# A change to a kernel

A Trainium2 kernel in Tile. Each change is traced through the code before it is run; then its result is given, and at the end why.

## The inputs

From the reference program:

~~~python
D_MODEL = 1024
BATCH = 1
SEQ = 1024
DEPTH = 2
N_META = 16
MIX_WIDTH = D_MODEL
DIFF_WIDTH = MIX_WIDTH // 2
FOX_WIDTH = MIX_WIDTH - DIFF_WIDTH
DIFF_QK_DIM = 64
DIFF_V_DIM = 2 * DIFF_QK_DIM
DIFF_HEADS = DIFF_WIDTH // DIFF_V_DIM
FOX_HEAD_DIM = 64
FOX_HEADS = FOX_WIDTH // FOX_HEAD_DIM
ROPE_THETA = 10000.0
Q_BLOCK = 128
NORM_EPS = 1e-6
SPLITS = (DIFF_HEADS * 2 * DIFF_QK_DIM, DIFF_HEADS * 2 * DIFF_QK_DIM, DIFF_WIDTH, DIFF_WIDTH,
          FOX_WIDTH, FOX_WIDTH, FOX_WIDTH, FOX_WIDTH, FOX_HEADS)
PROJ_WIDTH = sum(SPLITS)
kernel_name = 'hymba_diff_fox_hybrid'
_drawn_inputs = setup_inputs
def setup_inputs(seed: int = 0) -> dict:
    key = jax.random.key(seed)
    ks = jax.random.split(key, 14)
    f32 = jnp.float32
    x = jax.random.normal(ks[0], (BATCH, SEQ, D_MODEL), f32)
    meta_tokens = jax.random.normal(ks[1], (N_META, D_MODEL), f32)
    norm_g = 1.0 + 0.02 * jax.random.normal(ks[2], (DEPTH, D_MODEL), f32)
    w_in = jax.random.normal(ks[3], (DEPTH, D_MODEL, PROJ_WIDTH), f32) * D_MODEL ** -0.5
    b_forget = (jnp.linspace(1.0, 6.0, FOX_HEADS, dtype=f32)[None, :]
                + 0.1 * jax.random.normal(ks[4], (DEPTH, FOX_HEADS), f32))
    lam_q1 = 0.1 * jax.random.normal(ks[5], (DEPTH, DIFF_QK_DIM), f32)
    lam_k1 = 0.1 * jax.random.normal(ks[6], (DEPTH, DIFF_QK_DIM), f32)
    lam_q2 = 0.1 * jax.random.normal(ks[7], (DEPTH, DIFF_QK_DIM), f32)
    lam_k2 = 0.1 * jax.random.normal(ks[8], (DEPTH, DIFF_QK_DIM), f32)
    subln_g = 1.0 + 0.02 * jax.random.normal(ks[9], (DEPTH, DIFF_WIDTH), f32)
    w_out = jax.random.normal(ks[10], (DEPTH, MIX_WIDTH, D_MODEL), f32) * MIX_WIDTH ** -0.5
    final_g = 1.0 + 0.02 * jax.random.normal(ks[11], (D_MODEL,), f32)
    return {'x': x, 'meta_tokens': meta_tokens, 'norm_g': norm_g, 'w_in': w_in,
            'b_forget': b_forget, 'lam_q1': lam_q1, 'lam_k1': lam_k1, 'lam_q2': lam_q2,
            'lam_k2': lam_k2, 'subln_g': subln_g, 'w_out': w_out, 'final_g': final_g}
def setup_inputs(seed=0):
    import zlib
    import numpy as np
    out = dict(_drawn_inputs(seed))
    spreads = {}
    factors = {'norm_g': 2.963, 'subln_g': 6.469, 'final_g': 2.827}
    for name, (base, spread) in spreads.items():
        noise = np.random.default_rng([zlib.crc32(name.encode()), seed]).standard_normal(out[name].shape)
        drawn = base * np.exp(spread * noise) if base else spread * noise
        out[name] = __import__('jax').numpy.asarray(drawn.astype(out[name].dtype))
    for name, factor in factors.items():
        out[name] = (out[name] * factor).astype(out[name].dtype)
    return out
~~~

## The kernel

This version passes the check below. Lines that stand in the diff are not repeated here, as marked.

~~~python
import math
from contextlib import ExitStack
import numpy as np
import concourse.bass as bass
import concourse.tile as tile
from concourse import mybir
from concourse.masks import make_identity
from concourse.mybir import AxisListType as AX
from concourse._compat import with_exitstack
F32 = mybir.dt.float32
F32R = mybir.dt.float32r
BF16 = mybir.dt.bfloat16
I32 = mybir.dt.int32
AF = mybir.ActivationFunctionType
ALU = mybir.AluOpType
P = 128
NM = 16
SEQ = 1024
L = NM + SEQ
D = 1024
KT = D // P
NB = SEQ // P
# ... lines 23 to 30 stand in the diff
def hybrid_kernel(ctx: ExitStack, tc: tile.TileContext, x, meta, norm_g, w_in, b_forget,
                  lam_q1, lam_k1, lam_q2, lam_k2, subln_g, w_out, final_g, cos_t, sin_t, out):
    nc = tc.nc
    PS = bass.MemoryType.PSUM
    x2 = x[0]
    out2 = out[0]
# ... lines 37 to 43 stand in the diff
    dr = ctx.enter_context(tc.tile_pool(name="dr", bufs=1, space=bass.MemoryType.DRAM))
    ps_j = ctx.enter_context(tc.tile_pool(name="ps_j", bufs=2, space=PS))
    ps_s = ctx.enter_context(tc.tile_pool(name="ps_s", bufs=3, space=PS))
    ps_t = ctx.enter_context(tc.tile_pool(name="ps_t", bufs=2, space=PS))
    ps_o = ctx.enter_context(tc.tile_pool(name="ps_o", bufs=1, space=PS))
    def f32(ap):
        return ap.bitcast(F32) if ap.dtype == F32R else ap
    def dma(dst, src):
        nc.sync.dma_start(out=f32(dst), in_=f32(src))
    def pj(nm="pj"):
        return ps_j.tile([P, 512], F32, name=nm, tag="pj")
    def pss():
        return ps_s.tile([P, 512], F32, name="pss")
    def pt():
        return ps_t.tile([P, 512], F32, name="pt")
    def po():
        return ps_o.tile([P, 512], F32, name="po")
    def st(name):
        return big.tile([P, L], F32, name=name, tag="st", bufs=ST)
    def et(name):
        return big.tile([P, L], F32, name=name, tag="e", bufs=4)
    def q2t(name, dt=F32R):
        return big.tile([P, L], dt, name=name, tag="q2", bufs=2)
    ident = const.tile([P, P], F32, name="ident")
    make_identity(nc, ident)
    identb = const.tile([P, P], BF16, name="identb")
    make_identity(nc, identb)
    mask = const.tile([P, P], BF16, name="mask")
    nc.gpsimd.memset(mask, 0.0)
    nc.gpsimd.affine_select(out=mask, in_=mask, compare_op=ALU.is_ge, fill=NEG, base=0,
                            pattern=[[-1, P]], channel_multiplier=1)
    ones = const.tile([P, P], F32, name="ones")
    nc.vector.memset(ones, 1.0)
    epst = const.tile([P, 1], F32, name="epst")
    nc.vector.memset(epst, EPS)
    rawm_d = const.tile([P, 96], F32, name="rawm_d")
    nc.vector.memset(rawm_d, 0.0)
    nlam = const.tile([P, DEPTH], F32, name="nlam")
    gsc = const.tile([P, DEPTH, 4], F32, name="gsc")
    bft = const.tile([8, DEPTH], F32, name="bft")
    dma(bft, b_forget.rearrange("l h -> h l"))
    dma(gsc, subln_g.rearrange("l (h p) -> p l h", p=P))
    lamv = big.tile([P, 4, DEPTH, 64], F32, name="lamv", tag="st", bufs=ST)
    for i, v in enumerate((lam_q1, lam_k1, lam_q2, lam_k2)):
        dma(lamv[:, i], bcast_rows(v, P))
    lamp = big.tile([P, 2, DEPTH, 64], F32, name="lamp", tag="st", bufs=ST)
    nc.vector.tensor_tensor(out=lamp, in0=lamv[:, 0::2], in1=lamv[:, 1::2], op=ALU.mult)
    lams = const.tile([P, 2, DEPTH], F32, name="lams")
    nc.vector.tensor_reduce(out=lams, in_=lamp, axis=AX.X, op=ALU.add)
    nc.scalar.activation(lams, lams, AF.Exp)
    nc.vector.tensor_tensor(out=nlam, in0=lams[:, 1], in1=lams[:, 0], op=ALU.subtract)
    for l in range(DEPTH):
        li = 0.8 - 0.6 * math.exp(-0.3 * l)
        nc.vector.tensor_scalar(out=nlam[:, l:l + 1], in0=nlam[:, l:l + 1], scalar1=-li, scalar2=None, op0=ALU.add)
        nc.vector.tensor_scalar(out=gsc[:, l], in0=gsc[:, l], scalar1=0.5 * (1.0 - li), scalar2=None, op0=ALU.mult)
    XTh = const.tile([P, KT, L], F32R, name="XTh")
    XTl = const.tile([P, KT, L], F32R, name="XTl")
    h1 = dr.tile([L, D], F32, name="h1")
    ms = [dr.tile([P, L], F32, name=f"ms{j}") for j in range(8)]
    augq = dr.tile([8, 4, L], F32, name="augq")
    augk = dr.tile([8, 4, L], F32, name="augk")
    onesr = big.tile([8, L], F32R, name="onesr", tag="st", bufs=ST)
    nc.vector.tensor_copy(onesr[:, 0:512], ones[0:8, 0:1].broadcast_to([8, 512]))
    nc.vector.tensor_copy(onesr[:, 512:L], ones[0:8, 0:1].broadcast_to([8, L - 512]))
    for r in (0, 1):
        dma(augq[:, r], onesr)
        dma(augk[:, 2 + r], onesr)
    def blk(b):
        return (0, NM) if b == 0 else (NM + P * (b - 1), P)
    def rsqrt(dst, v, n, m, tmp):
        iy = dst[:n, :m].bitcast(I32)
        nc.vector.tensor_scalar(out=iy, in0=v[:n, :m].bitcast(I32), scalar1=1, scalar2=None,
                                op0=ALU.logical_shift_right)
        nc.vector.tensor_scalar(out=iy, in0=iy, scalar1=-1.0, scalar2=1597463007.0, op0=ALU.mult, op1=ALU.add)
        for _ in range(3):
            nc.vector.scalar_tensor_tensor(out=tmp[:n, :m], in0=dst[:n, :m], scalar=-0.5, in1=dst[:n, :m],
                                           op0=ALU.mult, op1=ALU.mult)
            nc.vector.tensor_tensor(out=tmp[:n, :m], in0=tmp[:n, :m], in1=v[:n, :m], op=ALU.mult)
            nc.vector.scalar_tensor_tensor(out=dst[:n, :m], in0=tmp[:n, :m], scalar=1.5, in1=dst[:n, :m],
                                           op0=ALU.add, op1=ALU.mult)
    def rms_rows(hb, n, gb, dst):
        ss = sm.tile([P, 8], F32, name="ss", tag="ss", bufs=4)
        nc.scalar.activation(dst[:n], hb[:n], AF.Square, accum_out=ss[:n, 0:1])
        nc.vector.tensor_scalar(out=ss[:n, 1:2], in0=ss[:n, 0:1], scalar1=1.0 / D, scalar2=EPS,
                                op0=ALU.mult, op1=ALU.add)
        rsqrt(ss[:, 2:3], ss[:, 1:2], n, 1, ss[:, 3:4])
        nc.vector.scalar_tensor_tensor(out=dst[:n], in0=hb[:n], scalar=ss[:n, 2:3], in1=gb[:n],
                                       op0=ALU.mult, op1=ALU.mult)
    def build_u(b, hb, gb):
        t0, n = blk(b)
        u = st("u")
        rms_rows(hb, n, gb, u[:, :D])
        for a in range(2):
            ps = pt()
            psv = ps[:, :4 * n].rearrange("p (k t) -> p k t", k=4)
            for k in range(4):
                nc.tensor.transpose(psv[:, k], u[:n, (4 * a + k) * P:(4 * a + k + 1) * P], ident[:n, :n])
            hv = XTh[:, 4 * a:4 * a + 4, t0:t0 + n]
            nc.scalar.copy(hv, psv)
            nc.vector.tensor_tensor(out=XTl[:, 4 * a:4 * a + 4, t0:t0 + n], in0=psv,
                                    in1=hv.bitcast(F32), op=ALU.subtract)
# ... lines 145 to 186 stand in the diff
            A.append(a)
            B.append(b)
        xl = st("xl")
        e = st("fe")
        for t0, n in CH_ALL:
            ps = pj()
# ... lines 193 to 199 stand in the diff
            nc.vector.scalar_tensor_tensor(out=xl[0:8, t0:t0 + n], in0=ps[0:8, :n], scalar=bft[:, l:l + 1],
                                           in1=e[0:8, t0:t0 + n], op0=ALU.add, op1=ALU.add)
            yield 16 * n / 2370.0
        X, E = xl[0:8], e[0:8]
        t = st("ft")[0:8]
        ln = st("fln")[0:8]
        nc.scalar.activation(E, X, AF.Abs)
        nc.scalar.activation(E, E, AF.Exp, scale=-1.0)
        nc.vector.tensor_scalar(out=t, in0=E, scalar1=1.0, scalar2=None, op0=ALU.add)
        nc.scalar.activation(ln, t, AF.Ln)
        nc.vector.tensor_scalar(out=t, in0=t, scalar1=-1.0, scalar2=None, op0=ALU.add)
        nc.vector.tensor_tensor(out=E, in0=E, in1=t, op=ALU.subtract)
        nc.scalar.activation(t, ln, AF.Exp, scale=-1.0)
        nc.vector.tensor_tensor(out=E, in0=E, in1=t, op=ALU.mult)
        nc.vector.tensor_tensor(out=E, in0=E, in1=ln, op=ALU.add)
        nc.vector.scalar_tensor_tensor(out=X, in0=X, scalar=0.0, in1=E, op0=ALU.min, op1=ALU.subtract)
        nc.vector.memset(t, 1.0)
        nc.vector.tensor_tensor_scan(out=ln, data0=t, data1=X, initial=0.0, op0=ALU.mult, op1=ALU.add)
        ch = st("ch")[0:8].bitcast(F32R)
        cl = st("cl")[0:8].bitcast(F32R)
        nc.vector.tensor_copy(ch, ln)
        nc.vector.tensor_tensor(out=cl, in0=ln, in1=ch.bitcast(F32), op=ALU.subtract)
        dma(augq[:, 2], ch)
        dma(augq[:, 3], cl)
        nh = st("nh")[0:8].bitcast(F32R)
        nl = st("nl")[0:8].bitcast(F32R)
        nc.vector.tensor_scalar(out=nh, in0=ch.bitcast(F32), scalar1=-1.0, scalar2=None, op0=ALU.mult)
        nc.vector.tensor_scalar(out=nl, in0=cl.bitcast(F32), scalar1=-1.0, scalar2=None, op0=ALU.mult)
        dma(augk[:, 0], nh)
        dma(augk[:, 1], nl)
        yield 0.0
    class Unit:
        pass
    def unit_cols(j):
        base = (128 * j) if j < 4 else (2048 + 128 * (j - 4))
        return base, base + 512, base + 1024, base + 1536
    def unit_proj(l, j, U, tabs):
        diff = j < 4
        cq, ck, cv, _ = unit_cols(j)
        tq = 0 if l == 0 else NM
        ch_q = CH_ALL if l == 0 else CH_REAL
        U.diff, U.j, U.l, U.tq = diff, j, l, tq
        lowhalf, tophalf = slice(0, 64), slice(64, 128)
        halves = (lowhalf, tophalf)
        def project(col, chunks, t_lo, scale, split):
            if not diff:
                def ev(ps, t0, n):
                    split(ps, 0, scale, t0, n)
                yield from proj(l, col, chunks, ev)
                return
            raw = st("raw")
            def ev(ps, t0, n):
                nc.scalar.activation(raw[:, t0:t0 + n], ps[:, :n], AF.Copy, scale=scale)
            yield from proj(l, col, chunks, ev)
            sw = st("sw")
            for a, b in ((0, 32), (32, 0), (64, 96), (96, 64)):
                dma(sw[a:a + 32, t_lo:], raw[b:b + 32, t_lo:])
            nc.vector.tensor_tensor(out=raw[:, t_lo:], in0=raw[:, t_lo:], in1=tabs[0][:, t_lo:], op=ALU.mult)
            nc.gpsimd.tensor_tensor(out=sw[:, t_lo:], in0=sw[:, t_lo:], in1=tabs[1][:, t_lo:], op=ALU.mult)
            nc.vector.tensor_tensor(out=raw[:, t_lo:], in0=raw[:, t_lo:], in1=sw[:, t_lo:], op=ALU.add)
            split(raw, t_lo, 1.0, t_lo, L - t_lo)
        def sub(dst, src, scale, hi):
            if scale == 1.0:
                nc.vector.tensor_tensor(out=dst, in0=src, in1=hi.bitcast(F32), op=ALU.subtract)
            else:
                nc.vector.scalar_tensor_tensor(out=dst, in0=src, scalar=scale, in1=hi.bitcast(F32),
                                               op0=ALU.mult, op1=ALU.subtract)
        def hi_part(dst, src, scale):
            if scale == 1.0:
# ... lines 269 to 358 stand in the diff
        if W <= 512:
            chs = [(0, W)]
        elif W <= 1024:
            chs = [(0, W // 2), (W // 2, W // 2)]
        else:
# ... lines 364 to 378 stand in the diff
            nc.vector.tensor_reduce(out=s[:, c:c + 1], in_=ps[:, :n], axis=AX.X, op=ALU.max, negate=True)
            pts.append((ps, c0, n))
        nch = len(chs)
        if nch > 1:
            nc.vector.tensor_reduce(out=s[:, 0:1], in_=s[:, 0:nch], axis=AX.X, op=ALU.min)
        for c, (ps, c0, n) in enumerate(pts):
            nc.scalar.activation(E[:, c0:c0 + n], ps[:, :n], AF.Exp, bias=s[:, 0:1], accum_out=s[:, 4 + c:5 + c])
        if nch > 1:
            nc.vector.tensor_reduce(out=s[:, 4:5], in_=s[:, 4:4 + nch], axis=AX.X, op=ALU.add)
        nc.vector.reciprocal(out=s[:, 7:8], in_=s[:, 4:5])
        return E, s[:, 7:8], W
    def probs(U, hd, i):
        if U.diff:
            E1, r1, W = scores(U, 0, i)
            E2, r2, _ = scores(U, 1, i)
            nc.vector.tensor_tensor(out=r2, in0=r2, in1=nlam[:, U.l:U.l + 1], op=ALU.mult)
            nc.gpsimd.tensor_scalar(out=E2[:, :W], in0=E2[:, :W], scalar1=r2, scalar2=1.0, op0=ALU.mult, op1=ALU.mult)
            nc.vector.scalar_tensor_tensor(out=E1[:, :W], in0=E1[:, :W], scalar=r1, in1=E2[:, :W],
                                           op0=ALU.mult, op1=ALU.add)
            return E1
        E, r, W = scores(U, hd, i)
        nc.gpsimd.tensor_scalar(out=E[:, :W], in0=E[:, :W], scalar1=r, scalar2=1.0, op0=ALU.mult, op1=ALU.mult)
        return E
    def finish_o(U, hd, ps, t0, n):
        OT = U.OT
        if U.diff:
            nc.scalar.copy(OT[:, t0:t0 + n], ps[:, :n])
            sq = ptp.tile([P, 256], F32, name="sq", tag="pm")
            nc.scalar.activation(sq[:, :n], ps[:, :n], AF.Square)
            pq = pt()
            nb = (n + P - 1) // P
            for b in range(nb):
                w = min(n, P)
                nc.tensor.matmul(pq[0:w, b:b + 1], lhsT=sq[:, P * b:P * b + w], rhs=ones[:, 0:1], start=True, stop=True)
            c0 = 0 if n < P else 1 + (t0 - NM) // P
            nc.vector.tensor_scalar(out=U.vr[0:w, 0, c0:c0 + nb], in0=pq[0:w, 0:nb], scalar1=1.0 / P, scalar2=EPS,
                                    op0=ALU.mult, op1=ALU.add)
        else:
            a = 64 * hd
            b = 64 - a
            tmp = ptp.tile([P, 256], F32, name="otmp", tag="pm")
            nc.scalar.copy(tmp[a:a + 64, :n], ps[b:b + 64, :n])
            nc.vector.tensor_tensor(out=OT[a:a + 64, t0:t0 + n], in0=ps[a:a + 64, :n], in1=tmp[a:a + 64, :n],
                                    op=ALU.add)
    def split_pt(ps, hi, lo):
        nc.scalar.copy(hi, ps)
        nc.vector.tensor_tensor(out=lo, in0=ps, in1=hi.bitcast(F32), op=ALU.subtract)
    def pv_meta(U, hd, o, pm, n, first, last):
        kk = 96 if U.diff else 64
        nc.tensor.matmul(o[:, :n], lhsT=U.Vm[0:kk, hd, :], rhs=pm[0:kk, :n], start=first, stop=last)
    def split_meta(U, ps, n):
        pm = ptp.tile([96, 256], F32R, name="pm")
        nc.scalar.copy(pm[0:32, :n], ps[0:32, :n])
        b = 32
        if U.diff:
            nc.scalar.copy(pm[32:64, :n], ps[0:32, :n])
            b = 64
        nc.vector.tensor_tensor(out=pm[b:b + 32, :n], in0=ps[0:32, :n], in1=pm[0:32, :n].bitcast(F32),
                                op=ALU.subtract)
        return pm
    def pv(U, hd, o, kb, hi, lo, last):
        if U.diff:
            nc.tensor.matmul(o[:, :256], lhsT=U.V[:, kb, 0, :], rhs=hi, start=False, stop=False)
            nc.tensor.matmul(o[:, :256], lhsT=U.V[:, kb, 1, :], rhs=hi, start=False, stop=False)
            nc.tensor.matmul(o[:, :256], lhsT=U.V[:, kb, 0, :], rhs=lo, start=False, stop=last)
        else:
# ... lines 445 to 464 stand in the diff
            nc.vector.tensor_tensor(out=s[0:16, 5:6], in0=s[0:16, 5:6], in1=nlam[0:16, U.l:U.l + 1], op=ALU.mult)
        for m in range(2):
            nc.vector.tensor_scalar(out=pm2[:, m, 0:16], in0=pm2[:, m, 0:16], scalar1=s[0:16, 4 + m:5 + m],
                                    scalar2=None, op0=ALU.mult)
        if U.diff:
            nc.vector.tensor_tensor(out=pm2[:, 0, 0:16], in0=pm2[:, 0, 0:16], in1=pm2[:, 1, 0:16], op=ALU.add)
        for hd in range(1 if U.diff else 2):
            ps = pt()
            nc.tensor.transpose(ps[0:32, 0:16], pm2[:, hd], ident[0:16, 0:16])
            pm = split_meta(U, ps, 16)
            o = po()
            pv_meta(U, hd, o, pm, 16, True, True)
            finish_o(U, hd, o, 0, 16)
    def attend(U, park):
        U.OT = big.tile([P, L], F32, name="OT", tag="ot", bufs=2)
        if U.diff:
            U.vr = sm.tile([P, 3, 12], F32, name="vr_", tag="subn", bufs=2)
        if U.l == 0:
            attend_meta(U)
            yield 1.0
        nh = 1 if U.diff else 2
        for c in range(4):
            for hd in range(nh):
                P0 = probs(U, hd, 2 * c)
                yield (1 + U.diff) * (NM + P * (2 * c + 1)) * 2 / 2370.0
                P1 = probs(U, hd, 2 * c + 1)
                yield (1 + U.diff) * (NM + P * (2 * c + 2)) * 2 / 2370.0
                o = po()
                ps = pt()
                nc.tensor.transpose(ps[0:32, 0:P], P0[:, 0:32], ident)
                nc.tensor.transpose(ps[0:32, P:2 * P], P1[:, 0:32], ident)
                pm = split_meta(U, ps, 256)
                pv_meta(U, hd, o, pm, 256, True, False)
                for g in range(c):
                    ps = pt()
                    for a in range(2):
                        k0 = NM + (2 * g + a) * P
                        for b, PP in enumerate((P0, P1)):
                            nc.tensor.transpose(ps[:, (2 * a + b) * P:(2 * a + b + 1) * P], PP[:, k0:k0 + P], ident)
                    hi = ptp.tile([P, 512], F32R, name="pth", bufs=3)
                    lo = ptp.tile([P, 512], F32R, name="ptl", bufs=2)
                    split_pt(ps, hi, lo)
                    for a in range(2):
                        sl = slice(256 * a, 256 * a + 256)
                        pv(U, hd, o, 2 * g + a, hi[:, sl], lo[:, sl], False)
                    yield 1.2
                ps = pt()
                k0 = NM + 2 * c * P
                nc.tensor.transpose(ps[:, 0:P], P0[:, k0:k0 + P], ident)
                nc.tensor.transpose(ps[:, P:2 * P], P1[:, k0:k0 + P], ident)
                nc.tensor.transpose(ps[:, 2 * P:3 * P], P1[:, k0 + P:k0 + 2 * P], ident)
                hi = ptp.tile([P, 512], F32R, name="pth", bufs=3)
                lo = ptp.tile([P, 512], F32R, name="ptl", bufs=2)
                nc.gpsimd.memset(hi[:, 0:P].bitcast(F32), 0.0)
                nc.gpsimd.memset(lo[:, 0:P].bitcast(F32), 0.0)
                split_pt(ps[:, 0:3 * P], hi[:, P:4 * P], lo[:, P:4 * P])
                pv(U, hd, o, 2 * c, hi[:, P:3 * P], lo[:, P:3 * P], False)
                hv = hi.rearrange("p (a t) -> p a t", t=P)[:, 0::3, :]
                lv = lo.rearrange("p (a t) -> p a t", t=P)[:, 0::3, :]
                pv(U, hd, o, 2 * c + 1, hv, lv, True)
                finish_o(U, hd, o, NM + 256 * c, 256)
                yield 1.2
        tq = U.tq
        OT = U.OT
        if U.diff:
            if U.l == 0:
                rsqrt(U.vr[:, 1], U.vr[:, 0], NM, 1, U.vr[:, 2])
            rsqrt(U.vr[:, 1, 1:9], U.vr[:, 0, 1:9], P, 8, U.vr[:, 2, 1:9])
            dg = et("dg")
            if U.l == 0:
                nc.vector.memset(dg[:, 0:NM], 0.0)
                nc.vector.tensor_scalar(out=dg[0:NM, 0:NM], in0=ident[0:NM, 0:NM], scalar1=U.vr[0:NM, 1, 0:1],
                                        scalar2=None, op0=ALU.mult)
            for b in range(NB):
                nc.vector.tensor_scalar(out=dg[:, NM + P * b:NM + P * b + P], in0=ident,
                                        scalar1=U.vr[:, 1, 1 + b:2 + b], scalar2=None, op0=ALU.mult)
            for t0, n in (CH_ALL if U.l == 0 else CH_REAL):
                ps = pt()
                nc.tensor.matmul(ps[:, :n], lhsT=ones, rhs=dg[:, t0:t0 + n], start=True, stop=True)
                nc.vector.scalar_tensor_tensor(out=OT[:, t0:t0 + n], in0=OT[:, t0:t0 + n],
                                               scalar=gsc[:, U.l, U.j:U.j + 1],
                                               in1=ps[:, :n], op0=ALU.mult, op1=ALU.mult)
                yield 0.5
        if park:
            dma(ms[U.j][:, tq:], OT[:, tq:])
    def drain(g):
        for _ in g:
            pass
    def weave(ga, gb, ta, tb):
        a = b = 0.0
        da = db = False
        while not (da and db):
            if not da and (db or a / ta <= b / tb):
                try:
                    a += next(ga)
                except StopIteration:
                    da = True
            else:
                try:
                    b += next(gb)
                except StopIteration:
                    db = True
    gb = st("gb")[:, :D]
    dma(gb, bcast_rows(norm_g[0], P))
    for b in range(NB + 1):
        t0, n = blk(b)
        hb = et("hb")[:, :D]
        dma(hb[:n], meta if b == 0 else x2[P * (b - 1):P * b])
        build_u(b, hb, gb)
    for l in range(DEPTH):
        tabs = (q2t("cos", F32), q2t("sin", F32))
        dma(tabs[0], cos_t)
        dma(tabs[1], sin_t)
        units = [Unit() for _ in range(8)]
        drain(unit_proj(l, 0, units[0], tabs))
        drain(forget(l))
        for j in range(8):
            if j < 7:
                drain(attend(units[j], j >= 4))
                drain(unit_proj(l, j + 1, units[j + 1], tabs))
                if j < 4:
                    drain(unit_gate(l, units[j], False))
            else:
                drain(attend(units[j], False))
                for jj in range(4, 8):
                    drain(unit_gate(l, units[jj], jj < 7))
        tq = 0 if l == 0 else NM
        for j in range(8):
            mt = st("mt")
            dma(mt[:, tq:], ms[j][:, tq:])
# ... lines 595 to 602 stand in the diff
            raw = st("wor")
            dma(raw[:, :D], w_out[l, P * k:P * k + P, :])
            pair = []
# ... lines 606 to 612 stand in the diff
        gb = st("gb")[:, :D]
        dma(gb, bcast_rows(norm_g[l + 1] if l + 1 < DEPTH else final_g, P))
        blocks = list(range(NB + 1)) if l == 0 else list(range(1, NB + 1))
        for b in blocks:
            t0, n = blk(b)
            hb = st("hb")[:, :D]
            if l == 0:
                dma(hb[:n], meta if b == 0 else x2[P * (b - 1):P * b])
            else:
                dma(hb[:n], h1[t0:t0 + n])
            m0 = t0
            for hf in range(2):
                ps = pj() if hf == 0 else pss()
                cnt = 0
                for k in range(KT):
                    for w, xx in ((0, XTh), (1, XTh), (0, XTl)):
                        nc.tensor.matmul(ps, lhsT=xx[:, k, m0:m0 + P], rhs=wo[k][w][:, 512 * hf:512 * hf + 512],
                                         start=(cnt == 0), stop=(cnt == 23))
                        cnt += 1
                nc.vector.tensor_tensor(out=hb[:n, 512 * hf:512 * hf + 512], in0=ps[:n],
                                        in1=hb[:n, 512 * hf:512 * hf + 512], op=ALU.add)
            if l == 0:
                if b > 0:
                    dma(h1[t0:t0 + n], hb[:n])
                build_u(b, hb, gb)
            else:
                o = st("fo")[:, :D]
                rms_rows(hb, n, gb, o)
                dma(out2[P * (b - 1):P * b], o)
_INS = ['x', 'meta_tokens', 'norm_g', 'w_in', 'b_forget', 'lam_q1', 'lam_k1', 'lam_q2', 'lam_k2',
        'subln_g', 'w_out', 'final_g']
_OUTS = [((1, SEQ, D), 'float32')]
def rope_tables():
    half = 32
    inv = (np.float32(10000.0) ** (-np.arange(half, dtype=np.float32) / np.float32(half))).astype(np.float32)
    ang = (np.arange(L, dtype=np.float32)[:, None] * inv[None, :]).astype(np.float32).astype(np.float64)
    cos = np.cos(ang).astype(np.float32).T
    sin = np.sin(ang).astype(np.float32).T
    return (np.ascontiguousarray(np.concatenate([cos, cos, cos, cos])),
            np.ascontiguousarray(np.concatenate([-sin, sin, -sin, sin])))
def kernel(**inputs):
    import concourse.bacc as _bacc
    from concourse.bass_utils import run_bass_kernel_spmd as _run
    nc = _bacc.Bacc("TRN2", target_bir_lowering=False, num_devices=1)
    arrays, args = {}, []
    named = [(n, np.ascontiguousarray(inputs[n])) for n in _INS]
    cos, sin = rope_tables()
    named += [("rope_cos", cos), ("rope_sin", sin)]
    for name, a in named:
        arrays[f"in_{name}_dram"] = a
        args.append(nc.dram_tensor(f"in_{name}_dram", a.shape, mybir.dt.from_np(a.dtype), kind="ExternalInput").ap())
    for i, (shape, dtype) in enumerate(_OUTS):
        dt = mybir.dt.from_np(np.dtype(dtype))
        args.append(nc.dram_tensor(f"out_{i}_dram", shape, dt, kind="ExternalOutput").ap())
    with tile.TileContext(nc) as tc:
        hybrid_kernel(tc, *args)
    r = _run(nc, [arrays], core_ids=[0])
    return r.results[0]["out_0_dram"]
~~~

## The check

Each version is built for the chip and then run in the instruction-level simulator with its race detector on. The run must end, and the outputs must be finite and agree with the reference within bounds. A version can fail by a data race, a semaphore race, a deadlock, NaN or inf, wrong values, a read of memory that it has not written, or a refusal by the build. The simulator fills memory that was never written with NaN and refuses most reads of bytes that still belong to an earlier tile. Tile gives a tile its slot at its first write; tiles of one tag take their slots in the order in which the code first writes them, while other ready work may be reordered; a deadlock over slots is found when the kernel is built.

## Change 1, to the kernel above

~~~diff
--- before.py
+++ after.py
@@ -23,8 +23,7 @@
 NEG = -1.0e30
 EPS = 1e-6
 DEPTH = 2
-WR = 2
-ST = 5
+ST = 4
 def bcast_rows(ap, n):
     return bass.AP(tensor=ap.tensor, offset=ap.offset, ap=[[0, n]] + list(ap.ap))
 @with_exitstack
@@ -37,7 +36,7 @@
     const = ctx.enter_context(tc.tile_pool(name="const", bufs=1))
     wp = ctx.enter_context(tc.tile_pool(name="wp", bufs=3))
     vp = ctx.enter_context(tc.tile_pool(name="vp", bufs=2))
-    stk = ctx.enter_context(tc.tile_pool(name="stk", bufs=3))
+    stk = ctx.enter_context(tc.tile_pool(name="stk", bufs=2))
     big = ctx.enter_context(tc.tile_pool(name="big", bufs=4))
     ptp = ctx.enter_context(tc.tile_pool(name="ptp", bufs=2))
     sm = ctx.enter_context(tc.tile_pool(name="sm", bufs=6))
@@ -145,42 +144,43 @@
     def load_w(l, col):
         his, los = [], []
         for hf in range(2):
-            raw = wp.tile([P, 4, P], F32, name="wraw", tag="wraw", bufs=WR)
-            dma(raw, w_in[l, 512 * hf:512 * hf + 512, col:col + P].rearrange(
-                "(k p) c -> p k c", p=P))
-            hi = wp.tile([P, 4, P], F32R, name="whi", tag="whi")
-            nc.gpsimd.tensor_scalar(out=hi, in0=raw, scalar1=1.0, scalar2=1.0, op0=ALU.mult, op1=ALU.mult)
-            lo = wp.tile([P, 4, P], F32R, name="wlo", tag="wlo")
-            nc.gpsimd.tensor_tensor(out=lo, in0=raw, in1=hi.bitcast(F32), op=ALU.subtract)
-            his.append(hi)
-            los.append(lo)
+            raw = wp.tile([P, 4, P], F32, name="wraw", tag="wraw", bufs=2)
+            dma(raw, w_in[l, 512 * hf:512 * hf + 512, col:col + P].rearrange("(k p) c -> p k c", p=P))
+            for qt in range(2):
+                r = raw[:, 2 * qt:2 * qt + 2]
+                hi = wp.tile([P, 2, P], F32R, name="whi", tag="whi", bufs=6)
+                nc.gpsimd.tensor_scalar(out=hi, in0=r, scalar1=1.0, scalar2=1.0, op0=ALU.mult, op1=ALU.mult)
+                lo = wp.tile([P, 2, P], F32R, name="wlo", tag="wlo", bufs=6)
+                nc.gpsimd.tensor_tensor(out=lo, in0=r, in1=hi.bitcast(F32), op=ALU.subtract)
+                his.append(hi)
+                los.append(lo)
         return his, los
     CH_ALL = [(0, 348), (348, 346), (694, 346)]
     CH_REAL = [(NM, 512), (NM + 512, 512)]
+    CH_BLK = [(0, NM + 2 * P), (NM + 2 * P, 3 * P), (NM + 5 * P, 3 * P)]
     def proj(l, col, chunks, evac):
         his, los = load_w(l, col)
         for t0, n in chunks:
             ps = pj(f"pj_{l}_{col}")
             cnt = 0
-            for hf in range(2):
-                for k in range(4):
-                    kk = 4 * hf + k
-                    for w, xx in ((his[hf], XTh), (los[hf], XTh), (his[hf], XTl)):
-                        nc.tensor.matmul(ps[:, :n], lhsT=w[:, k, :], rhs=xx[:, kk, t0:t0 + n],
-                                         start=(cnt == 0), stop=(cnt == 23))
-                        cnt += 1
+            for k in range(KT):
+                hi, lo = his[k // 2][:, k % 2, :], los[k // 2][:, k % 2, :]
+                for w, xx in ((hi, XTh), (lo, XTh), (hi, XTl)):
+                    nc.tensor.matmul(ps[:, :n], lhsT=w, rhs=xx[:, k, t0:t0 + n],
+                                     start=(cnt == 0), stop=(cnt == 23))
+                    cnt += 1
             evac(ps, t0, n)
             yield 24 * n / 2370.0
     def forget(l):
-        raw = wp.tile([P, KT, 8], F32, name="wf", tag="wraw", bufs=WR)
+        raw = wp.tile([P, KT, 8], F32, name="wf", tag="wraw", bufs=2)
         dma(raw, w_in[l, :, 4096:4104].rearrange("(k p) c -> p k c", p=P))
         A, B = [], []
-        for hf in range(2):
-            a = wp.tile([P, 4, P], F32R, name="wfa", tag="whi")
-            b = wp.tile([P, 4, P], F32R, name="wfb", tag="wlo")
+        for qt in range(4):
+            a = wp.tile([P, 2, P], F32R, name="wfa", tag="whi", bufs=6)
+            b = wp.tile([P, 2, P], F32R, name="wfb", tag="wlo", bufs=6)
             nc.gpsimd.memset(a.bitcast(F32), 0.0)
             nc.gpsimd.memset(b.bitcast(F32), 0.0)
-            r = raw[:, 4 * hf:4 * hf + 4]
+            r = raw[:, 2 * qt:2 * qt + 2]
             nc.vector.tensor_copy(a[:, :, 0:8], r)
             nc.vector.tensor_tensor(out=a[:, :, 32:40], in0=r, in1=a[:, :, 0:8].bitcast(F32), op=ALU.subtract)
             nc.vector.tensor_copy(b[:, :, 32:40], r)
@@ -193,7 +193,7 @@
             cnt = 0
             for kk in range(KT):
                 for w, xx in ((A, XTh), (B, XTl)):
-                    nc.tensor.matmul(ps[:, :n], lhsT=w[kk // 4][:, kk % 4, :], rhs=xx[:, kk, t0:t0 + n],
+                    nc.tensor.matmul(ps[:, :n], lhsT=w[kk // 2][:, kk % 2, :], rhs=xx[:, kk, t0:t0 + n],
                                      start=(cnt == 0), stop=(cnt == 15))
                     cnt += 1
             nc.scalar.copy(e[0:8, t0:t0 + n], ps[32:40, :n])
@@ -269,90 +269,95 @@
                 nc.scalar.copy(dst, src)
             else:
                 nc.scalar.activation(dst, src, AF.Copy, scale=scale)
-        U.Ka = [stk.tile([P, L], F32R, name="ka") for _ in range(2)]
-        U.Kb = [stk.tile([P, L], F32R, name="kb") for _ in range(2)]
+        U.K1 = [stk.tile([P, L], F32R, name=f"k{m}") for m in range(2)]
         def split_k(src, c0, scale, t0, n):
             for m in range(2):
-                s = halves[m]
-                x = src[s, c0:c0 + n]
-                hi = U.Ka[m][s, t0:t0 + n]
+                x = src[halves[m], c0:c0 + n]
+                hi = U.K1[m][halves[m], t0:t0 + n]
                 hi_part(hi, x, scale)
-                d = s if diff else lowhalf
-                sub(U.Kb[m][d, t0:t0 + n], x, scale, hi)
+                sub(U.K1[m][halves[1 - m], t0:t0 + n], x, scale, hi)
         yield from project(ck, CH_ALL, 0, 1.0, split_k)
-        for m in range(2):
-            dma(U.Ka[m][halves[1 - m]], U.Ka[m][halves[m]])
-            if diff:
-                dma(U.Kb[m][halves[1 - m]], U.Kb[m][halves[m]])
-            else:
-                dma(U.Kb[m][64:68], augk[2 * (j - 4) + m])
-        U.Q1 = [stk.tile([P, L], F32R, name="q1") for _ in range(2)]
+        U.Qa = [stk.tile([P, L], F32R, name=f"qa{m}") for m in range(2)]
+        if diff:
+            ql = stk.tile([P, L], F32R, name="ql", tag="ql")
+            U.Qb = [ql[halves[m]] for m in range(2)]
+            U.Kb = [U.K1[m][halves[m]] for m in range(2)]
+            lo_at = halves
+        else:
+            k2 = [stk.tile([P, L], F32R, name="k2a", tag="ql"), q2t("k2b")]
+            q2 = [st("q2").bitcast(F32R) for m in range(2)]
+            for m in range(2):
+                dma(k2[m][0:64], U.K1[m][halves[m]])
+                dma(k2[m][64:68], augk[2 * (j - 4) + m])
+                dma(q2[m][64:68, tq:], augq[2 * (j - 4) + m, :, tq:])
+            U.Qb = [q2[m][0:68] for m in range(2)]
+            U.Kb = [k2[m][0:68] for m in range(2)]
+            lo_at = (lowhalf, lowhalf)
         def split_q(src, c0, scale, t0, n):
             for m in range(2):
                 x = src[halves[m], c0:c0 + n]
-                hi = U.Q1[m][halves[m], t0:t0 + n]
+                hi = U.Qa[m][halves[m], t0:t0 + n]
                 hi_part(hi, x, scale)
-                sub(U.Q1[m][halves[1 - m], t0:t0 + n], x, scale, hi)
+                sub((ql if diff else q2[m])[lo_at[m], t0:t0 + n], x, scale, hi)
         yield from project(cq, ch_q, tq, 0.125, split_q)
-        if diff:
-            U.Q2 = U.Q1
-        else:
-            U.Q2 = [q2t("q2") for _ in range(2)]
-            for m in range(2):
-                dma(U.Q2[m][0:64, tq:], U.Q1[m][halves[m], tq:])
-                dma(U.Q2[m][64:68, tq:], augq[2 * (j - 4) + m, :, tq:])
-        vr = st("vr")
-        def evv(ps, t0, n):
-            nc.scalar.activation(vr[:, t0:t0 + n], ps[:, :n], AF.Copy, scale=1.0 if diff else 0.5)
-        yield from proj(l, cv, CH_ALL, evv)
+        for m in range(2):
+            dma(U.Qa[m][halves[1 - m], tq:], U.Qa[m][halves[m], tq:])
         V = vp.tile([P, NB, 2, P], F32R, name="V")
         V4 = V.rearrange("p b a (c d) -> p b (a c) d", d=64)
-        for g in range(2):
+        Vm = vp.tile([96, 2, P], F32R, name="Vm")
+        def evv(ps, t0, n):
+            vr = big.tile([P, 512], F32, name="vr", tag="ck", bufs=2)
+            nc.scalar.activation(vr[:, :n], ps[:, :n], AF.Copy, scale=1.0 if diff else 0.5)
+            tok = t0
+            if t0 == 0:
+                rm3 = rawm_d.rearrange("p (r c) -> p r c", r=3)
+                for r in ((0, 1, 2) if diff else (0, 1)):
+                    nc.vector.tensor_copy(rm3[:, r, 0:NM], vr[:, 0:NM])
+                ps = pj("vt")
+                nc.tensor.transpose(ps[0:96, 0:P], rawm_d, ident)
+                if diff:
+                    nc.scalar.copy(Vm[:, 0, :], ps[0:96, 0:P])
+                    nc.vector.tensor_tensor(out=Vm[32:64, 0, :], in0=ps[32:64, 0:P],
+                                            in1=Vm[32:64, 0, :].bitcast(F32), op=ALU.subtract)
+                else:
+                    Vm4 = Vm.rearrange("p a (c d) -> p (a c) d", d=64)
+                    src = ps[0:96, 0:P].rearrange("p (m d) -> p m d", m=2)
+                    nc.scalar.copy(Vm4[:, 0::3, :], src)
+                    nc.vector.tensor_tensor(out=Vm4[:, 1:3, :], in0=src, in1=Vm4[:, 0::3, :].bitcast(F32),
+                                            op=ALU.subtract)
+                tok = NM
+            b0 = (tok - NM) // P
+            nb = (t0 + n - tok) // P
             ps = pj("vt")
-            psv = ps.rearrange("p (b d) -> p b d", b=4)
-            for b in range(4):
-                t0 = NM + (4 * g + b) * P
-                nc.tensor.transpose(psv[:, b], vr[:, t0:t0 + P], ident)
+            for b in range(nb):
+                o = tok + b * P - t0
+                nc.tensor.transpose(ps[:, b * P:(b + 1) * P], vr[:, o:o + P], ident)
             if diff:
-                hv, lv, src = V[:, 4 * g:4 * g + 4, 0, :], V[:, 4 * g:4 * g + 4, 1, :], psv
+                hv, lv = V[:, b0:b0 + nb, 0, :], V[:, b0:b0 + nb, 1, :]
+                src = ps[:, :nb * P].rearrange("p (b d) -> p b d", d=P)
             else:
-                hv, lv = V4[:, 4 * g:4 * g + 4, 0::3, :], V4[:, 4 * g:4 * g + 4, 1:3, :]
-                src = ps.rearrange("p (b m d) -> p b m d", b=4, m=2)
+                hv, lv = V4[:, b0:b0 + nb, 0::3, :], V4[:, b0:b0 + nb, 1:3, :]
+                src = ps[:, :nb * P].rearrange("p (b m d) -> p b m d", m=2, d=64)
             nc.scalar.copy(hv, src)
             nc.vector.tensor_tensor(out=lv, in0=src, in1=hv.bitcast(F32), op=ALU.subtract)
-        rawm = rawm_d
-        rm3 = rawm.rearrange("p (r c) -> p r c", r=3)
-        for r in ((0, 1, 2) if diff else (0, 1)):
-            nc.vector.tensor_copy(rm3[:, r, 0:NM], vr[:, 0:NM])
-        ps = pj("vt")
-        nc.tensor.transpose(ps[0:96, 0:P], rawm, ident)
-        Vm = vp.tile([96, 2, P], F32R, name="Vm")
-        if diff:
-            nc.scalar.copy(Vm[:, 0, :], ps[0:96, 0:P])
-            nc.vector.tensor_tensor(out=Vm[32:64, 0, :], in0=ps[32:64, 0:P], in1=Vm[32:64, 0, :].bitcast(F32),
-                                    op=ALU.subtract)
-        else:
-            Vm4 = Vm.rearrange("p a (c d) -> p (a c) d", d=64)
-            src = ps[0:96, 0:P].rearrange("p (m d) -> p m d", m=2)
-            nc.scalar.copy(Vm4[:, 0::3, :], src)
-            nc.vector.tensor_tensor(out=Vm4[:, 1:3, :], in0=src, in1=Vm4[:, 0::3, :].bitcast(F32), op=ALU.subtract)
+        yield from proj(l, cv, CH_BLK, evv)
         U.V, U.Vm = V, Vm
     def unit_gate(l, U, from_dram):
         tq = U.tq
         cz = unit_cols(U.j)[3]
-        gate = big.tile([P, L], F32, name="gate", tag="gate", bufs=1)
-        def evz(ps, t0, n):
-            nc.scalar.activation(gate[:, t0:t0 + n], ps[:, :n], AF.Tanh, scale=0.5)
-            nc.vector.scalar_tensor_tensor(out=gate[:, t0:t0 + n], in0=gate[:, t0:t0 + n], scalar=1.0,
-                                           in1=ps[:, :n], op0=ALU.add, op1=ALU.mult)
-        yield from proj(l, cz, CH_ALL if l == 0 else CH_REAL, evz)
         if from_dram:
-            OT = st("otl")
+            OT = big.tile([P, L], F32, name="otl", tag="ot", bufs=2)
             dma(OT[:, tq:], ms[U.j][:, tq:])
         else:
             OT = U.OT
-        nc.vector.tensor_tensor(out=gate[:, tq:], in0=OT[:, tq:], in1=gate[:, tq:], op=ALU.mult)
-        dma(ms[U.j][:, tq:], gate[:, tq:])
+        def evz(ps, t0, n):
+            gt = big.tile([P, 512], F32, name="gt", tag="ck", bufs=2)
+            nc.scalar.activation(gt[:, :n], ps[:, :n], AF.Tanh, scale=0.5)
+            nc.vector.scalar_tensor_tensor(out=gt[:, :n], in0=gt[:, :n], scalar=1.0,
+                                           in1=ps[:, :n], op0=ALU.add, op1=ALU.mult)
+            nc.vector.tensor_tensor(out=OT[:, t0:t0 + n], in0=OT[:, t0:t0 + n], in1=gt[:, :n], op=ALU.mult)
+        yield from proj(l, cz, CH_ALL if l == 0 else CH_REAL, evz)
+        dma(ms[U.j][:, tq:], OT[:, tq:])
     def scores(U, m, i):
         t = NM + P * i
         W = NM + P * (i + 1)
@@ -364,15 +369,14 @@
             chs = [(0, 348), (348, 346), (694, 346)]
         s = sm.tile([P, 8], F32, name="sst", tag="sst", bufs=8)
         E = et("E")
-        kq = P if U.diff else 68
         pts = []
         for c, (c0, n) in enumerate(chs):
             ps = pss()
             nn = max(n, 256)
-            nc.tensor.matmul(ps[:, :nn], lhsT=U.Q1[m][:, t:t + P], rhs=U.Ka[m][:, c0:c0 + nn],
+            nc.tensor.matmul(ps[:, :nn], lhsT=U.Qa[m][:, t:t + P], rhs=U.K1[m][:, c0:c0 + nn],
                              start=True, stop=False)
             last = c == len(chs) - 1
-            nc.tensor.matmul(ps[:, :nn], lhsT=U.Q2[m][0:kq, t:t + P], rhs=U.Kb[m][0:kq, c0:c0 + nn],
+            nc.tensor.matmul(ps[:, :nn], lhsT=U.Qb[m][:, t:t + P], rhs=U.Kb[m][:, c0:c0 + nn],
                              start=False, stop=not last)
             if last:
                 nc.tensor.matmul(ps[:, n - P:n], lhsT=identb, rhs=mask, start=False, stop=True)
@@ -445,20 +449,16 @@
             nc.tensor.matmul(o[:, :256], lhsT=U.V[:, kb, hd, :], rhs=hi, start=False, stop=False)
             nc.tensor.matmul(o[:, :256], lhsT=U.V[:, kb, hd, :], rhs=lo, start=False, stop=last)
     def attend_meta(U):
-        ps = pss()
         s = sm.tile([P, 8], F32, name="sst", tag="sst", bufs=8)
-        kq = P if U.diff else 68
         pm2 = sm.tile([16, 2, 32], F32, name="pm2", tag="pm2", bufs=2)
         nc.vector.memset(pm2, 0.0)
         for m in range(2):
-            r = ps[:, 16 * m:16 * m + 16]
-            nc.tensor.matmul(r, lhsT=U.Q1[m][:, 0:P], rhs=U.Ka[m][:, 0:NM], start=True, stop=False)
-            nc.tensor.matmul(r, lhsT=U.Q2[m][0:kq, 0:P], rhs=U.Kb[m][0:kq, 0:NM], start=False, stop=False)
-            nc.tensor.matmul(r, lhsT=identb, rhs=mask[:, 0:NM], start=False, stop=True)
-        sv = ps[0:16, 0:32].rearrange("p (m k) -> p m k", m=2)
-        nc.vector.tensor_reduce(out=s[0:16, 0:2], in_=sv, axis=AX.X, op=ALU.max, negate=True)
-        for m in range(2):
-            nc.scalar.activation(pm2[:, m, 0:16], sv[:, m], AF.Exp, bias=s[0:16, m:m + 1],
+            ps = pss()
+            nc.tensor.matmul(ps[:, 0:NM], lhsT=U.Qa[m][:, 0:P], rhs=U.K1[m][:, 0:NM], start=True, stop=False)
+            nc.tensor.matmul(ps[:, 0:NM], lhsT=U.Qb[m][:, 0:P], rhs=U.Kb[m][:, 0:NM], start=False, stop=False)
+            nc.tensor.matmul(ps[:, 0:NM], lhsT=identb, rhs=mask[:, 0:NM], start=False, stop=True)
+            nc.vector.tensor_reduce(out=s[0:16, m:m + 1], in_=ps[0:16, 0:NM], axis=AX.X, op=ALU.max, negate=True)
+            nc.scalar.activation(pm2[:, m, 0:16], ps[0:16, 0:NM], AF.Exp, bias=s[0:16, m:m + 1],
                                  accum_out=s[0:16, 2 + m:3 + m])
         nc.vector.reciprocal(out=s[0:16, 4:6], in_=s[0:16, 2:4])
         if U.diff:
@@ -595,8 +595,8 @@
             nc.scalar.copy(XTh[:, j, tq:], mt[:, tq:])
             nc.vector.tensor_tensor(out=XTl[:, j, tq:], in0=mt[:, tq:], in1=XTh[:, j, tq:].bitcast(F32),
                                     op=ALU.subtract)
-        slots = [("q1", stk)] * 3 + [("ka", stk)] * 3 + [("kb", stk)] * 3 + [("e", big)] * 4 + [("q2", big)] * 2 + [("gate", big)]
-        nb_ = {"q1": 3, "ka": 3, "kb": 3, "e": 4, "q2": 2, "gate": 1}
+        slots = [(t, stk) for t in ("k0", "k1", "qa0", "qa1", "ql") for _ in range(2)] + [("q2", big)] * 2 + [("e", big)] * 4
+        nb_ = {"e": 4}
         wo = []
         si = 0
         for k in range(KT):
@@ -606,7 +606,7 @@
             for _ in range(2):
                 tg, pl = slots[si]
                 si += 1
-                pair.append(pl.tile([P, L], F32R, name=f"wo_{tg}", tag=tg, bufs=nb_[tg]))
+                pair.append(pl.tile([P, L], F32R, name=f"wo_{tg}", tag=tg, bufs=nb_.get(tg, 2)))
             nc.scalar.copy(pair[0][:, :D], raw[:, :D])
             nc.gpsimd.tensor_tensor(out=pair[1][:, :D], in0=raw[:, :D], in1=pair[0][:, :D].bitcast(F32), op=ALU.subtract)
             wo.append(pair)
~~~

### Trace

1. Hunks in order.
- `WR` goes; `ST` drops from 5 to 4 slots for tag `st`.
- `stk` drops from 3 to 2 slots per tag.
- `load_w`, `proj`, `forget`: `whi` and `wlo` become `[P, 2, P]` tiles with six slots, indexed `k // 2`, `k % 2`; `CH_BLK` is new.
- `unit_proj`: `K1`, `Qa`, `ql`, `k2`, `q2` replace `Ka`, `Kb`, `Q1`, `Q2`; fox `q2` takes tag `st`; V is evacuated per chunk through tag `ck`.
- `unit_gate`: gating per chunk in place on `OT`; `otl` takes tag `ot`.
- `scores`, `attend_meta`: new operands; one `pss` tile per map.
- Output projection: a new `slots` list.

2. Weight quarters. `his[2*hf+qt]` holds k-tiles 4hf+2qt and 4hf+2qt+1. For k = 0, 5, 7 the index gives `his[0][:,0]`, `his[2][:,1]`, `his[3][:,1]`, which is right. Four of six slots are live per projection. In `forget`, four `a` and four `b` tiles fit six slots, and `raw[:, 2*qt:2*qt+2]` matches `kk // 2`.

3. Does `forget` run in four `st` slots? `xl`, `fe`, `ft`, `fln` are all live at `tensor_tensor(out=E, in0=E, in1=t, op=ALU.subtract)`: four of four. `X` and `t` are last read by the scan, `E` just before it. `ch` and `cl` then take freed slots beside `ln`; `ln` ends at the write of `cl`; `nh` and `nl` join `ch` and `cl`, four again. Beforehand, unit 0 is diff; its `sw` ends in the add into `raw`, and its `raw` in `split(raw, ...)`. The first `gb` ends with the last `build_u`. No fifth live tile.

4. Other `st` users. Fox unit: two `q2` tiles, no `raw` or `sw` because `project` returns early. `drain(attend(units[j]...))` precedes `unit_proj(l, j + 1)`, so the older pair depends only on earlier work; two plus two is four. Output loop: `gb`, `hb`, `u` or `fo` is three. With `gb`, three slots rotate; `hb(b)` and `u(b)` are written before `hb(b+1)`, and `u(b)` needs a slot held at worst by `u(b-1)` or `hb(b-1)`, both finishable. This closes.

5. Tag `q2`, two slots. `tabs` holds both until the last RoPE multiply, in `unit_proj(l, 3)`. `k2b` is first written in unit 4, later. Unit 5's `k2b` takes the other slot. The `wo_q2` pair needs the `k2b` of units 6 and 7 finished, which `attend` does earlier.

6. Tag `ot`, two slots. j = 3: `attend(3)` writes OT3, `unit_gate(3)` ends it. Units 4 to 6 park by `dma(ms[U.j]...)`. OT7 stays live until gate 7; `otl` of 4, 5, 6 use the other slot in turn, each freed by its own store. No cycle forms.

7. The `slots` list has 10 + 2 + 4 = 16 entries for 8 × 2 tiles. Each `stk` tag appears twice with two slots; `k2a` shares `ql`. Whether `name=f"k{m}"` yields tag `k0` or the variable's name: if the two K tiles shared one tag they would still fit two slots, at a different space total. SBUF tiles of 4160 bytes: old `stk` 9, `st` 5, `gate` 1, total 15; new `stk` 10, `st` 4, plus `ck` 4096 bytes, 64 bytes fewer. `whi` and `wlo` stay 6144 each.

8. Score arithmetic. `K1[0]` = [hi; lo], `K1[1]` = [lo; hi]. `Qa[m]` = [hi; hi] after the copy DMA over `tq:`. The first matmul gives qh·kh + qh·kl. Diff second matmul: `ql[halves[m]]` against `K1[m][halves[m]]` gives ql·kh; both operands start at partition 64m. Fox: `q2[m][0:64]` is q low, `k2[m][0:64]` is k high, rows 64:68 pair `augq` (1, 1, ch, cl) with `augk` (nh, nl, 1, 1). The values are right, the ql·kl term dropped.

9. Reads against writes. For l = 1 the q tiles are written from column 16; `scores` reads `t:t+P` from t = 16, and `attend_meta` runs only for l = 0. K columns: i = 0 has n = 144, nn = 256, inside L; i = 7 last chunk 694 + 346 = 1040. `k2[m]` rows 0:68 are written over all columns. `q2[m]` is first written by the aug DMA, then rows 0:64 by `split_q`.

10. Partition legality of `sub`. Fox: `in0` is PSUM and `in1` is `hi` in SBUF, one SBUF input. Diff: `raw[halves[m]]` and `hi` both start at 64m; only the output moves, to `halves[1-m]` for K, to `halves[m]` for q. Output starts are 0 or 64, quadrant-aligned.

11. Row tiles in one bank. In diff `scores`, the group in one `ps` is: 128 rows; then 64 rows at partition 0 (m = 0) or 64 (m = 1); then, in the last chunk, the mask with 128 rows. The Trainium skill, "PSUM — Partial Sum Buffer", states that different row tiles of one tiling mode must not write one bank together. Within one bank there is only one 64-row tile per map; its neighbours are full-height, occupy its rows too, and are of another tiling mode. The m = 0 and m = 1 64-row matmuls go to separate `pss()` tiles. `attend_meta` now takes `ps = pss()` inside the `m` loop, so rows 0:64 and rows 64:128 never share a live bank. Slot reuse waits on the Exp reader. No conflicting pair is found; how the detector treats a 64-row tile next to a full one, the Trainium skill does not say.

12. `evv` and tag `pj`, two slots. Chunks: (0, 272), (272, 384), (656, 384), ending at 1040. Chunk 0: tok = 16, b0 = 0, nb = 2, offsets 16 and 144. Chunk 1: b0 = 2, nb = 3, offsets 0, 128, 256. Chunk 2: b0 = 5, nb = 3. All eight blocks are written. `ps` is a parameter, so rebinding it after the Copy is harmless. The projection tile is freed by that Copy; the two `vt` tiles follow in code order before the next chunk's tile, so chunk 1 cannot take a slot ahead of them. `rawm_d` row group 2 is stale for fox units but written, and `pv_meta` reads only 64 rows; the fox `Vm` writes are unchanged. The width 272 is even and within one bank.

13. Gate. OT × (tanh(z/2) + 1) × z per chunk covers `tq:` in both chunk lists, as before. For diff, `OT` is normalised before the gate; the store to `ms` follows every chunk. `otl` load and store on one `ms` tile are chained through `OT`.

14. Weighing. No slot cycle, unwritten read, wrong index or space growth is found. The riskiest new access is the 64-row diff matmul at partition 64 inside a shared accumulation group; the per-map `ps = pss()` removes the only pairing of different row tiles in one bank. Next is tag `st` at exactly four live tiles in `forget`. The forecast is a pass.

Verdict before the run: it passes the check (chance of passing: 70 in 100).

### Result

The version passed the check.

## Why change 1 passed

A near version failed with a data race:

~~~text
PsumBankConflict: PSUM bank conflict (core 0): PE WRITE(pss_918) and the earlier PE WRITE(pss_918) both use PSUM bank 2, partitions 0-31, and nothing orders them: the earlier instruction is PE instruction #347 and engine PE is only synchronized with PE instructions through #313. PSUM collision: two Tensor Engine matmuls from different row tiles (stationary operands at SBUF partitions 0 and 64, tiling mode 64x128) write the same PSUM bank quadrant (partitions 0-127 and 0-127) without ordering. The PE array runs different row tiles of one tiling mode concurrently; on trn2 this is NRT error 1004 (PSUM_COLLISION) at 4 or more fp32 columns per matmul and silently wrong sums at 1-2 columns.
[cut]
~~~

From that version to this one:

~~~diff
--- before.py
+++ after.py
@@ -450,17 +450,14 @@
             nc.tensor.matmul(o[:, :256], lhsT=U.V[:, kb, hd, :], rhs=lo, start=False, stop=last)
     def attend_meta(U):
-        ps = pss()
         s = sm.tile([P, 8], F32, name="sst", tag="sst", bufs=8)
         pm2 = sm.tile([16, 2, 32], F32, name="pm2", tag="pm2", bufs=2)
         nc.vector.memset(pm2, 0.0)
         for m in range(2):
-            r = ps[:, 16 * m:16 * m + 16]
-            nc.tensor.matmul(r, lhsT=U.Qa[m][:, 0:P], rhs=U.K1[m][:, 0:NM], start=True, stop=False)
-            nc.tensor.matmul(r, lhsT=U.Qb[m][:, 0:P], rhs=U.Kb[m][:, 0:NM], start=False, stop=False)
-            nc.tensor.matmul(r, lhsT=identb, rhs=mask[:, 0:NM], start=False, stop=True)
-        sv = ps[0:16, 0:32].rearrange("p (m k) -> p m k", m=2)
-        nc.vector.tensor_reduce(out=s[0:16, 0:2], in_=sv, axis=AX.X, op=ALU.max, negate=True)
-        for m in range(2):
-            nc.scalar.activation(pm2[:, m, 0:16], sv[:, m], AF.Exp, bias=s[0:16, m:m + 1],
+            ps = pss()
+            nc.tensor.matmul(ps[:, 0:NM], lhsT=U.Qa[m][:, 0:P], rhs=U.K1[m][:, 0:NM], start=True, stop=False)
+            nc.tensor.matmul(ps[:, 0:NM], lhsT=U.Qb[m][:, 0:P], rhs=U.Kb[m][:, 0:NM], start=False, stop=False)
+            nc.tensor.matmul(ps[:, 0:NM], lhsT=identb, rhs=mask[:, 0:NM], start=False, stop=True)
+            nc.vector.tensor_reduce(out=s[0:16, m:m + 1], in_=ps[0:16, 0:NM], axis=AX.X, op=ALU.max, negate=True)
+            nc.scalar.activation(pm2[:, m, 0:16], ps[0:16, 0:NM], AF.Exp, bias=s[0:16, m:m + 1],
                                  accum_out=s[0:16, 2 + m:3 + m])
         nc.vector.reciprocal(out=s[0:16, 4:6], in_=s[0:16, 2:4])
~~~

The change makes the second score matmul of a diff unit 64 rows tall: `U.Qb = [ql[halves[m]] for m in range(2)]`, so its stationary operand starts at partition 0 for m = 0 and at partition 64 for m = 1. The deciding rule is in the message and in the Trainium skill, "PSUM — Partial Sum Buffer", which agree: different row tiles of one tiling mode must not write one bank quadrant without ordering.

The near version took `ps = pss()` once and gave each map `ps[:, 16 * m:16 * m + 16]`: disjoint columns, one bank. The message names two PE writes to `pss_918`, stationary partitions 0 and 64, mode 64x128; these are the two `lhsT=U.Qb[m][:, 0:P]` matmuls in `attend_meta`, the only `pss` tile of the near version that 64-row operands starting at partitions 0 and 64 both write. Each writes 16 columns, above the 4 that the message gives for error 1004. The two full-height matmuls issued between them did not count as ordering for the detector; whether they would separate the pair on a chip is not run.

The original kernel shared the tile safely because its second matmul took `lhsT=U.Q2[m][0:kq, 0:P]`, which starts at partition 0 for both maps, as its other operands do.

Here `ps = pss()` stands inside `for m in range(2)`, so each map has its own tile, and a reused slot waits for the earlier tile's readers. `scores` already takes a tile per map and chunk.

The trace in hindsight. Step 11 decided it: it found the 64-row operands at partitions 0 and 64 and closed the risk with `ps = pss()` inside the `m` loop, the line whose absence failed the near version. Its open doubt, a 64-row matmul beside full-height ones in one bank, is settled for the detector only; on a chip, not run. Step 7 left open whether `name=f"k{m}"` yields tag `k0`; the old `slots` tags `q1`, `ka`, `kb`, equal to the tile names, point to yes, and the pass shows that the space fits. Step 4 did not trace the `st` tiles `mt` and `wor`; the build found no slot deadlock there.

To carry over, when a change shrinks a matmul's contraction to a 64-row slice that starts at partition 0 for one call and 64 for another, check every PSUM tile those calls write: disjoint columns of one tile can still share a bank, and two row tiles of one tiling mode must not write one bank quadrant without an ordering between their writes.
